# Adaptive-normalised transformer block with two attention groups and product-key experts

A Trainium2 kernel in Tile, and a series of changes to it. Each change is traced through the code, then its result is given.

The kernel normalises and modulates `x`, runs a neighbourhood and a dilated attention group of eight heads each, and then mixes 128 chunks of experts selected by product keys. Every weight block listed in `order` passes through `unit()`, which loads a `raw` tile and splits it into `hi` and `lo` F32R tiles, so that each product with it is formed from three matmuls. The list `order` fixes which weights each successive `unit()` call receives. TensorE accumulates in PSUM, which ScalarE and VectorE evacuate; these two and GpSimd share the work of normalising, taking softmaxes and selecting the top sixteen keys. Tile places the semaphores from the recorded reads and writes, and the pool slots bound how far loads run ahead.

## The inputs

The reference program's inputs, by name, type and shape:

~~~text
x: float32 [1, 256, 1024]
c: float32 [1, 1024]
ada_w: float32 [1, 1024, 6144]
ada_b: float32 [1, 6144]
norm1_g: float32 [1, 1024]
w_in: float32 [1, 1024, 3072]
na_rpb: float32 [1, 8, 15, 31]
out_norm_na_g: float32 [1, 512]
out_norm_dil_g: float32 [1, 512]
w_out: float32 [1, 1024, 1024]
norm2_g: float32 [1, 1024]
peer_wq: float32 [1, 1024, 2048]
peer_subkeys: float32 [1, 2, 128, 128]
peer_u: float32 [1, 16384, 1024]
peer_v: float32 [1, 16384, 1024]
final_g: float32 [1024]
~~~

## The kernel

This version passes the check below.

~~~python
import numpy as np
from contextlib import ExitStack
import concourse.bass as bass
import concourse.tile as tile
from concourse import mybir
F32 = mybir.dt.float32
F32R = mybir.dt.float32r
I32 = mybir.dt.int32
U32 = mybir.dt.uint32
AF = mybir.ActivationFunctionType
OP = mybir.AluOpType
AX = mybir.AxisListType
D = 1024
S = 256
HD = 64
NH = 8
NKEY = 128
TOPK = 16
NEXP = NKEY * NKEY
EPS = 1e-6
BIG = 1e30
LOW = -3e38
AHEAD = 28
BESIDE = 38
LEAD = 1
LATE = 2
E2AT = 0
HOLD = 1
GATE2 = 90
ENDLEAD = 2
LAST = 3
XV = 2
HV = 0
GIB = 8
WI = 'bbbbbbbb'
LEADS = (0, 1, 2, 2, 2, 2, 2, 2)
WARM = (3, 1)
QC = 4
WO = "bbbbbbbb"
KX = 'bbcc'
MASK = 0
CP = (4, 4, 4, 4, 4, 4, 9, 9)
NPAIR = 2
PRE = 2
KW = "cbcbcbcc"
KV = "bccc"
HEADS = ((), (0, 1), (2, 3), (4, 5), (6, 7), (8, 9), (10, 11), (12, 13), (14, 15), (), (), ())
ADA = (1, 1, 1, 1, 1, 1, 1, 1, 1, 1, 1, 1)
NP = 4
NB = [TOPK // (a + 1) for a in range(TOPK)]
START = [sum(NB[:a]) for a in range(TOPK)]
NCAND = sum(NB)
C_C, C_ADAB, C_N1, C_N2, C_ON = 0, 8, 56, 64, 72
NCOLS = 80
def body(tc, xT, cols, ada, w_in, e2, w_out, wq, sk, u, v, fg, const, dil, out, dump=None):
    nc = tc.nc
    with ExitStack() as top:
        P0 = top.enter_context(tc.tile_pool(name="p0", bufs=1))
        UN = top.enter_context(tc.tile_pool(name="units", bufs=4))
        DR = top.enter_context(tc.tile_pool(name="dr", bufs=1, space=bass.MemoryType.DRAM))
        PM = top.enter_context(tc.tile_pool(name="pm", bufs=2, space=bass.MemoryType.PSUM))
        def dmp(name, ap):
            if dump is not None and name in dump:
                nc.gpsimd.dma_start(dump[name], ap)
        def load(src):
            t = UN.tile([128, 1024], F32, tag="raw", name="raw")
            nc.sync.dma_start(t, src)
            return t
        def split(raw, eng):
            hi = UN.tile([128, 1024], F32R, tag="hi", name="hi")
            nc.scalar.activation(hi, raw, AF.Copy)
            lo = UN.tile([128, 1024], F32R, tag="lo", name="lo")
            eng.tensor_tensor(lo, raw, hi.bitcast(F32), op=OP.subtract)
            return hi, lo
        order = []
        for i in range(4):
            order += [(w_in[0, 2 * i + j], KW[2 * i + j]) for j in range(2)]
            extra = [(w_in[0, 8 + i], KV[i]), (w_in[1, i], KX[i])]
            at = len(order) - (i == 3)
            order[at:at] = extra
        rest = [w_in[1, 8 + i] for i in range(4)] + [w_in[1, 4 + 2 * i + w] for i in range(2) for w in range(2)]
        order += list(zip(rest, WI))
        order += [(w_out[g, i], WO[4 * g + i]) for g in range(2) for i in range(4)]
        order += [(wq[i], "c" if i < QC else "b") for i in range(16)]
        order += [(u[i], "b") for i in range(AHEAD + BESIDE)]
        order += [(v[i], "c") for i in range(AHEAD + BESIDE - 1)]
        for i in range(AHEAD + BESIDE - 1, NKEY - LAST):
            order += [(u[i + 1], "c"), (v[i], "c")]
        order += [(u[i], "c") for i in range(NKEY - LAST + 1, NKEY)]
        order += [(v[i], "c") for i in range(NKEY - LAST, NKEY)]
        ready = []
        taken = [0, 0]
        lead = [0]
        def unit():
            while len(ready) <= min(taken[0] + lead[0], len(order) - 1):
                src, kind = order[len(ready)]
                taken[1] += kind == "a"
                eng = nc.gpsimd if kind == "b" or kind == "a" and taken[1] % 2 else nc.vector
                ready.append(split(load(src), eng))
            taken[0] += 1
            return ready[taken[0] - 1]
        def mm3(ps, wh, wl, ah, al, first, last):
            nc.tensor.matmul(ps, wh, ah, start=first, stop=False)
            nc.tensor.matmul(ps, wh, al, start=False, stop=False)
            return nc.tensor.matmul(ps, wl, ah, start=False, stop=last)
        def mmT(ps, hl, act):
            h = hl[0].rearrange("p (k c) -> p k c", k=8)
            l = hl[1].rearrange("p (k c) -> p k c", k=8)
            for k in range(8):
                ins = mm3(ps, h[:, k, :], l[:, k, :], act[0][:, k, :], act[1][:, k, :], k == 0, k == 7)
            return ins
        col = P0.tile([128, NCOLS], F32)
        nc.sync.dma_start(col, cols)
        cst = P0.tile([128, 320], F32)
        ident, iota, mask = cst[:, 0:128], cst[:, 128:256], cst[:, 256:320]
        ones = P0.tile([128, 128], F32)
        nc.vector.memset(ones, 1.0)
        eps = P0.tile([128, 1], F32)
        nc.vector.memset(eps, EPS)
        half = P0.tile([128, 2], F32)
        nc.vector.memset(half, -0.5)
        mod = P0.tile([128, 6, 8], F32)
        def act_tiles(name):
            return tuple(P0.tile([128, 8, S], F32R, tag="h" + x, name=name + x) for x in "hl")
        x1d = DR.tile([2, 128, D], F32)
        g2d = DR.tile([8, 128], F32)
        sild = DR.tile([1, D], F32)
        iT = P0.tile([128, S], F32)
        jT = P0.tile([128, S], F32)
        gT = P0.tile([128, S], F32)
        def rstd(m, pool):
            r = pool.tile([128, 2], F32, name="rs", bufs=2)
            rstd.ins = nc.gpsimd.tensor_tensor(r, m, half, op=OP.pow).ins
            return r
        pre2 = top.enter_context(ExitStack())
        with ExitStack() as pre:
            PP = pre.enter_context(tc.tile_pool(name="pp", bufs=2, space=bass.MemoryType.PSUM))
            A = ExitStack()
            PA = A.enter_context(tc.tile_pool(name="pa", bufs=1))
            x_s = PA.tile([128, 8, S], F32)
            sq = PA.tile([128, 8, S], F32, tag="xd", name="sq1")
            zero = PA.tile([128, 512], F32, tag="xt", name="zero", bufs=2)
            nc.gpsimd.memset(zero, 0.0)
            nc.sync.dma_start(cst, const)
            sil = PA.tile([128, 8], F32)
            nc.scalar.activation(sil, col[:, C_C:C_C + 8], AF.Exp, scale=-1.0)
            nc.vector.tensor_scalar(sil, sil, 1.0, None, op0=OP.add)
            nc.vector.reciprocal(sil, sil)
            nc.vector.tensor_mul(sil, sil, col[:, C_C:C_C + 8])
            dg8 = PA.tile([128, 8, 128], F32, tag="e2s", name="dg8")
            nc.vector.tensor_tensor(dg8, ident[:, None, :].to_broadcast([128, 8, 128]), sil[:, :, None].to_broadcast([128, 8, 128]),
                                    op=OP.mult)
            silb = PA.tile([128, D], F32)
            for i in range(2):
                ps = PP.tile([128, 512], F32, tag="acc", name="silp")
                nc.tensor.matmul(ps, ones, dg8[:, 4 * i:4 * i + 4, :].rearrange("p k c -> p (k c)"), start=True, stop=True)
                nc.scalar.activation(silb[:, i * 512:(i + 1) * 512], ps, AF.Copy)
            gain0 = {s: PA.tile([128, 8], F32, name=f"gain0{s}") for s in (1, 4)}
            gain = {s: PA.tile([128, 8], F32, name=f"gain{s}") for s in (1, 4)}
            for s in gain0:
                nc.vector.tensor_scalar(gain0[s], col[:, C_ADAB + 8 * s:C_ADAB + 8 * s + 8], 1.0, None, op0=OP.add)
            def block_sum(s, k, raw):
                m = mod[:, s, k:k + 1]
                init = 0.0 if s in gain else col[:, C_ADAB + 8 * s + k:C_ADAB + 8 * s + k + 1]
                nc.vector.tensor_tensor_reduce(raw, raw, silb, 1.0, init, OP.mult, OP.add, m)
                if s in gain:
                    c = (C_N1 if s == 1 else C_N2) + k
                    nc.vector.tensor_scalar(gain[s][:, k:k + 1], m, gain0[s][:, k:k + 1], col[:, c:c + 1], op0=OP.add, op1=OP.mult)
            def load_pair(b, step, tag, n):
                raw = PA.tile([128, 2, D], F32, tag=tag, name="araw", bufs=n)
                nc.sync.dma_start(raw, bass.AP(tensor=ada.tensor, offset=ada.offset + b * 128 * D,
                                               ap=[[D, 128], [step * 128 * D, 2], [1, D]]))
                return raw
            raws = {}
            def load_first(k):
                raws[k] = load_pair(k, 8, *(("pair", NPAIR), ("pair", NPAIR), ("oTh", 1), ("oTl", 1), ("e2s", 1))[k % 5])
            def ada_unit(s, k):
                raw = load_pair(8 * s + 2 * k, 1, "pair", NPAIR)
                for i in range(2):
                    block_sum(s, 2 * k + i, raw[:, i, :])
            def warm(n):
                for i in range(n):
                    ps = PP.tile([128, 512], F32, tag="PT", name="warm")
                    nc.tensor.matmul(ps, ones, silb[:, 0:512], start=True, stop=True)
            def x1_square(b):
                t = PA.tile([128, S], F32, tag="p", name="xsq", bufs=NP)
                nc.scalar.activation(t, x_s[:, b, :], AF.Square)
                if b == 0:
                    x1_square.sum = t
                elif b < 7:
                    nc.vector.tensor_add(x1_square.sum, x1_square.sum, t)
                return t
            def x1_copy(b0):
                for T in range(2):
                    tp = PP.tile([128, 512], F32, tag="PT", name="xp")
                    for b in range(4):
                        nc.tensor.transpose(tp[:, b * 128:(b + 1) * 128], x_s[:, b0 + b, T * 128:(T + 1) * 128], ident)
                    xt = PA.tile([128, 512], F32, tag="xt", name="xt", bufs=2)
                    nc.scalar.activation(xt, tp, AF.Copy)
                    nc.scalar.dma_start(x1d[T, :, b0 * 128:(b0 + 4) * 128], xt)
            def spread(r, pool, tag, act=False):
                dg = PA.tile([128, 2, 128], F32, tag="dg", name="dg")
                ps = pool.tile([128, 512], F32, tag=tag, name="rps")
                if act:
                    for T in range(2):
                        nc.scalar.activation(dg[:, T, :], ident, AF.Copy, scale=r[:, T:T + 1])
                else:
                    nc.vector.tensor_tensor(dg, ident[:, None, :].to_broadcast([128, 2, 128]),
                                            r[:, :, None].to_broadcast([128, 2, 128]), op=OP.mult)
                nc.tensor.matmul(ps[:, :S], ones, dg.rearrange("p t c -> p (t c)"), start=True, stop=True)
                return ps[:, :S]
            def mean_sq(ssq, n):
                m = PA.tile([128, 2], F32, name="ms", bufs=2)
                for T in range(2):
                    nc.scalar.activation(m[:, T:T + 1], ssq[T], AF.Identity, scale=1.0 / n, bias=eps)
                return m
            def normed(rb, k, eng):
                eng.tensor_mul(xr[:, k, :], x_s[:, k, :], rb)
            def modulate(g, sh, dst, k, dve, eng):
                gk, b = g[:, k:k + 1], mod[:, sh, k:k + 1]
                t = PA.tile([128, S], F32, tag="t8", name="t8", bufs=4)
                hi = dst[0][:, k, :]
                nc.scalar.activation(hi, xr[:, k, :], AF.Identity, scale=gk, bias=b)
                if dve:
                    nc.vector.tensor_scalar(t, xr[:, k, :], gk, b, op0=OP.mult, op1=OP.add)
                else:
                    nc.scalar.activation(t, xr[:, k, :], AF.Identity, scale=gk, bias=b)
                eng.tensor_tensor(dst[1][:, k, :], t, hi.bitcast(F32), op=OP.subtract)
            xv = xT.rearrange("p (k t) -> p k t", k=8)
            for i in range(2):
                nc.sync.dma_start(x_s[:, 4 * i:4 * i + 4, :], xv[:, 4 * i:4 * i + 4, :])
            for k in range(PRE):
                load_first(k)
            def bank(pool, tag):
                t = pool.tile([128, 512], F32, tag=tag, name="qkp")
                nc.tensor.matmul(t, ones, zero, start=True, stop=False)
                return t
            qkp = [bank(PM, "mm"), bank(PM, "mm"), bank(PP, "PT"), bank(PP, "PT")]
            for i in range(2):
                nc.scalar.activation(sq[:, 4 * i:4 * i + 4, :], x_s[:, 4 * i:4 * i + 4, :], AF.Square)
                nc.vector.tensor_add(sq[:, 4 * i:4 * i + 2, :], sq[:, 4 * i:4 * i + 2, :], sq[:, 4 * i + 2:4 * i + 4, :])
            nc.vector.tensor_add(sq[:, 0:2, :], sq[:, 0:2, :], sq[:, 4:6, :])
            ssq = PP.tile([128, 256], F32, tag="S", name="ssq")
            for T in range(2):
                for i in range(2):
                    nc.tensor.matmul(ssq[:, T:T + 1], sq[:, i, T * 128:(T + 1) * 128], ones[:, 0:1], start=i == 0, stop=i == 1)
            rb = PA.tile([128, S], F32)
            rb_ins = nc.scalar.activation(rb, spread(rstd(mean_sq([ssq[:, T:T + 1] for T in range(2)], D), PA), PP, "acc", True), AF.Copy)
            with tc.issue_after(rstd.ins):
                nc.gpsimd.dma_start(sild, silb[0:1, :])
            xr = PA.tile([128, 8, S], F32, tag="xd", name="xr1")
            h1 = act_tiles("h1")
            q_s = [PA.tile([128, 4, S], F32, name=f"q{g}") for g in range(2)]
            k_s = [PA.tile([128, 4, S], F32, name=f"k{g}") for g in range(2)]
            v_s = [PA.tile([128, 2, 512], F32, name=f"v{g}") for g in range(2)]
            ada_left = [(s, k) for s in (2, 3, 4) for k in range(4)]
            def more_ada():
                if ada_left:
                    ada_unit(*ada_left.pop(0))
            def qk_out(g, which, b, ps):
                if which == 0:
                    nc.scalar.activation(q_s[g][:, b, :], ps, AF.Copy, scale=-HD ** -0.5)
                elif g == 0:
                    nc.vector.tensor_copy(k_s[g][:, b, :], ps)
                else:
                    nc.scalar.activation(k_s[g][:, b, :], ps, AF.Copy)
            def qk_unit(g, which, b):
                hl = unit()
                ps = PM.tile([128, 512], F32, tag="mm", name="ps")
                mmT(ps[:, :S], hl, h1)
                qk_out(g, which, b, ps[:, :S])
            def slices(k, ps, w):
                for c in range(w[0].shape[1] // 128):
                    o = ps[c // 2][:, c % 2 * S:(c % 2 + 1) * S]
                    for x, a in ((0, 0), (0, 1), (1, 0)):
                        nc.tensor.matmul(o, w[x][:, c * 128:(c + 1) * 128], h1[a][:, k, :], start=False,
                                         stop=k == 7 and c % 2 == 1 and x == 1)
                    yield
            def x_unit(i):
                hl = unit()
                if i == 0:
                    xp.extend([bank(PP, "S"), bank(PP, "S")])
                for kk in range(2):
                    for _ in slices(2 * i + kk, xp, [t[:, kk * 512:(kk + 1) * 512] for t in hl]):
                        pass
            xp = []
            def qk_slice(k, hl):
                for c, _ in enumerate(slices(k, qkp, hl)):
                    if c == CP[k]:
                        next_block(k + 2)
            vps = {}
            def v_unit(g, b):
                hl = unit()
                if b == 0:
                    vps[g] = [(PM if g else PP).tile([128, 512], F32, tag="mm" if g else "acc", name="vps") for _ in range(2)]
                for kk in range(2):
                    for T in range(2):
                        a = [h1[x][:, 2 * b + kk, T * 128:(T + 1) * 128] for x in range(2)]
                        w = [hl[x][:, kk * 512:(kk + 1) * 512] for x in range(2)]
                        mm3(vps[g][T], a[0], a[1], w[0], w[1], b == 0 and kk == 0, b == 3 and kk == 1)
                if b == 3:
                    nc.scalar.activation(v_s[g][:, 0, :], vps[g][0], AF.Copy)
                    nc.vector.tensor_copy(v_s[g][:, 1, :], vps[g][1])
            osb = {}
            probs = {}
            def att_scores(g, h):
                o = (h % 2) * 64
                ri = PA.tile([128, 2], F32, tag="ri", name="ri", bufs=4)
                ps = []
                for T in range(2):
                    sp = PP.tile([128, 256], F32, tag="S", name="sp")
                    nc.tensor.matmul(sp, q_s[g][o:o + 64, h // 2, T * 128:(T + 1) * 128], k_s[g][o:o + 64, h // 2, :],
                                     start=True, stop=True)
                    if g == 0:
                        bias = e2s[:, h, 2 - 2 * T:6 - 2 * T, :].rearrange("p s k -> p (s k)")
                    else:
                        bias = dls[:, h, 128 - 128 * T:384 - 128 * T]
                    st = PA.tile([128, 256], F32, tag="st", name="st", bufs=3)
                    mn = PA.tile([128, 1], F32, tag="mn", name="mn", bufs=4)
                    nc.vector.tensor_tensor_reduce(st, sp, bias, 1.0, 3e38, OP.add, OP.min, mn)
                    p = PA.tile([128, 256], F32, tag="p", name="p", bufs=NP)
                    nc.scalar.activation(p, st, AF.Exp, scale=-1.0, bias=mn, accum_out=ri[:, T:T + 1])
                    ps.append(p)
                probs[g, h] = ps, ri
            def att_turn(g, h):
                ps, ri = probs[g, h]
                pT = PP.tile([128, 2, 2, 128], F32, tag="PT", name="pTp")
                for T in range(2):
                    for b in range(2):
                        nc.tensor.transpose(pT[:, b, T, :], ps[T][:, b * 128:(b + 1) * 128], ident)
                pts = PA.tile([128, 2, 2, 128], F32, tag="pts", name="pts", bufs=2)
                nc.scalar.activation(pts, pT, AF.Copy)
                nc.vector.reciprocal(ri, ri)
                probs[g, h] = pts, ri
            def att_values(g, h):
                pts, ri = probs.pop((g, h))
                if h == 0:
                    osb[g] = PA.tile([128, 2, 512], F32, name=f"os{g}")
                op = PP.tile([128, 2, HD], F32, tag="acc", name="op")
                for T in range(2):
                    for b in range(2):
                        nc.tensor.matmul(op[:, T, :], pts[:, b, T, :], v_s[g][:, b, h * HD:(h + 1) * HD],
                                         start=b == 0, stop=b == 1)
                nc.vector.tensor_tensor(osb[g][:, :, h * HD:(h + 1) * HD], op, ri[:, :, None].to_broadcast([128, 2, HD]),
                                        op=OP.mult)
            oT = (PA.tile([128, 8, S], F32R, tag="oTh", name="oTh"), PA.tile([128, 8, S], F32R, tag="oTl", name="oTl"))
            def att_block(g, b):
                tp = PP.tile([128, 512], F32, tag="PT", name="tp")
                for T in range(2):
                    nc.tensor.transpose(tp[:, T * 128:(T + 1) * 128], osb[g][:, T, b * 128:(b + 1) * 128], ident)
                gn = col[:, C_ON + 4 * g + b:C_ON + 4 * g + b + 1]
                hi = oT[0][:, 4 * g + b, :]
                nc.scalar.activation(hi, tp[:, :S], AF.Copy, scale=gn)
                nc.vector.scalar_tensor_tensor(oT[1][:, 4 * g + b, :], tp[:, :S], gn, hi.bitcast(F32),
                                               op0=OP.mult, op1=OP.subtract)
            rbs = {}
            def att_norm(g):
                sq = PA.tile([128, 2], F32, tag="osq", name="osq")
                scr = PA.tile([128, 512], F32, tag="scr", name="scr")
                for T in range(2):
                    nc.scalar.activation(scr, osb[g][:, T, :], AF.Square, accum_out=sq[:, T:T + 1])
                rbs[g] = PA.tile([128, S], F32, name=f"rb{g}")
                ps = spread(rstd(mean_sq([sq[:, T:T + 1] for T in range(2)], 512), PA), PP, "acc")
                nc.scalar.activation(rbs[g], ps, AF.Copy)
            def wo_unit(g, c2):
                hl = unit()
                hv = [t.rearrange("p (k c) -> p k c", k=4) for t in hl]
                for cc in range(2):
                    ps = PM.tile([128, 512], F32, tag="mm", name="ps")
                    for k in range(4):
                        mm3(ps[:, :S], hv[0][:, k, cc * 128:(cc + 1) * 128], hv[1][:, k, cc * 128:(cc + 1) * 128],
                            oT[0][:, 4 * g + k, :], oT[1][:, 4 * g + k, :], k == 0, k == 3)
                    b = 2 * c2 + cc
                    t = PA.tile([128, S], F32, tag="t8", name="yt", bufs=4)
                    nc.vector.tensor_mul(t, ps[:, :S], rbs[g])
                    nc.vector.scalar_tensor_tensor(x_s[:, b, :], t, mod[:, 2, b:b + 1], x_s[:, b, :],
                                                   op0=OP.mult, op1=OP.add)
            def next_block(k):
                for s in range(2):
                    block_sum(s, k, raws[k][:, s, :])
                normed(rb, k, nc.vector if k < XV else nc.gpsimd)
                modulate(gain[1], 0, h1, k, False, nc.vector if k < HV else nc.gpsimd)
            next_block(0)
            next_block(1)
            for k in range(8):
                lead[0] = LEADS[k]
                with tc.issue_after(rb_ins.ins):
                    hl = unit() if k < 7 else None
                if k + PRE < 8:
                    load_first(k + PRE)
                if k == 7:
                    v_unit(0, 3)
                    x_unit(3)
                    hl = unit()
                qk_slice(k, hl)
                if k % 2 and k < 7:
                    v_unit(0, k // 2)
                    x_unit(k // 2)
            e2s = PA.tile([128, NH, 6, 64], F32, tag="e2s", name="e2s")
            e3 = e2s.rearrange("p h s k -> p (h s) k")
            lead[0] = LEAD
            for c in range(8):
                qk_out(0, c // 4, c % 4, qkp[c // 2][:, c % 2 * S:(c % 2 + 1) * S])
            for c in range(4):
                qk_out(1, c // 2, c % 2, xp[c // 2][:, c % 2 * S:(c % 2 + 1) * S])
            dmp("h1", h1[0].bitcast(F32))
            steps = [lambda i=i: v_unit(1, i) for i in range(4)]
            steps += [lambda i=i, w=w: qk_unit(1, w, i) for i in range(2, 4) for w in range(2)]
            steps += [lambda i=i: wo_unit(0, i) for i in range(4)]
            queue = [h for hs in HEADS for h in hs]
            at = {h: i for i, hs in enumerate(HEADS) for h in hs}
            for i in range(len(steps)):
                if i == E2AT:
                    nc.sync.dma_start(e2s, e2.rearrange("p (h s k) -> p h s k", h=NH, s=6))
                steps[i]()
                for n in range(ADA[i]):
                    more_ada()
                if i == MASK:
                    nc.vector.tensor_tensor(e3, mask[:, None, :].to_broadcast([128, NH * 6, 64]), e3, op=OP.subtract)
                for d, stage in ((0, att_scores), (1, att_turn), (2, att_values), (3, att_block)):
                    for h in queue:
                        if at[h] + d == i and (d < 3 or h % 2):
                            stage(h // 8, h % 8 if d < 3 else h % 8 // 2)
                            if d == 2 and h % 8 == 7:
                                att_norm(h // 8)
                            if d == 0 and h == 7:
                                dls = PA.tile([128, NH, 384], F32, tag="xd", name="dls")
                                nc.sync.dma_start(dls, dil.rearrange("p (h s) -> p h s", h=NH))
            att_block(1, 3)
            while ada_left:
                more_ada()
            dmp("oT", oT[0].bitcast(F32))
            for i in range(4):
                wo_unit(1, i)
                for b in (2 * i, 2 * i + 1):
                    last = x1_square(b)
                if i == 1:
                    x1_copy(0)
            ssq = [PP.tile([128, 512], F32, tag="acc", name="ssq2") for _ in range(2)]
            for n, t in enumerate((x1_square.sum, last)):
                for T in range(2):
                    nc.tensor.matmul(ssq[T][:, 0:1], t[:, T * 128:(T + 1) * 128], ones[:, 0:1], start=n == 0, stop=n == 1)
            m = mean_sq([ssq[T][:, 0:1] for T in range(2)], D)
            x1_copy(4)
            warm(WARM[0])
            dmp("x1T", x_s)
            rb = spread(rstd(m, PA), PP, "S")
            warm(WARM[1])
            h2 = act_tiles("h2")
            xr = PA.tile([128, 8, S], F32, tag="xd", name="xr2")
            for k in range(8):
                normed(rb, k, nc.vector)
                modulate(gain[4], 3, h2, k, True, nc.gpsimd if k % 2 else nc.vector)
            dmp("h2", h2[0].bitcast(F32))
            A.close()
            GAP = top.enter_context(tc.tile_pool(name="gap", bufs=1))
            GA = GAP.tile([128, AHEAD, S], F32)
            WK = top.enter_context(tc.tile_pool(name="wk", bufs=2))
            mm_ins = {}
            def u_chunk(i):
                hl = unit()
                ps = PM.tile([128, 512], F32, tag="mm", name="ps")
                mm_ins[i] = mmT(ps[:, :S], hl, h2).ins
                return ps
            B = ExitStack()
            PB = B.enter_context(tc.tile_pool(name="pb", bufs=1))
            def query():
                return PB.tile([128, S], F32, tag="qt", name="qt", bufs=3)
            qts = {(0, 0): query()}
            sks = PB.tile([128, 2, NKEY], F32)
            nc.sync.dma_start(sks, sk.rearrange("p (a n) -> p a n", a=2))
            tv = PB.tile([128, 2, 2, NH, TOPK], F32)
            ti = PB.tile([128, 2, 2, NH, TOPK], U32)
            tf = PB.tile([128, 2, 2, NH, TOPK], F32)
            def top16(vals, idx, src, scr):
                nc.vector.max(vals[:, 0:8], src)
                nc.vector.max_index(idx[:, 0:8], vals[:, 0:8], src)
                nc.vector.match_replace(scr, vals[:, 0:8], src, LOW)
                nc.vector.max(vals[:, 8:16], scr)
                nc.vector.max_index(idx[:, 8:16], vals[:, 8:16], scr)
            scores = {}
            def q_unit(h, p):
                hl = unit()
                ps = PM.tile([128, 512], F32, tag="mm", name="ps")
                mmT(ps[:, :S], hl, h2)
                if (h, p) not in qts:
                    qts[h, p] = query()
                nc.scalar.activation(qts[h, p], ps[:, :S], AF.Copy)
            def score(h, p):
                qt = qts.pop((h, p))
                sp = PP.tile([128, 2, NKEY], F32, tag="S", name="scp")
                for T in range(2):
                    nc.tensor.matmul(sp[:, T, :], qt[:, T * 128:(T + 1) * 128], sks[:, p, :], start=True, stop=True)
                ss = PB.tile([128, 2, NKEY], F32, tag="ss", name="ss", bufs=16)
                nc.scalar.activation(ss, sp, AF.Copy)
                scores[h, p] = ss
            def best_keys(h):
                for p in range(2):
                    for T in range(2):
                        s2 = PB.tile([128, NKEY], F32, tag="s2", name="s2", bufs=2)
                        top16(tv[:, T, p, h, :], ti[:, T, p, h, :], scores[h, p][:, T, :], s2)
            cv = PB.tile([128, 2, NH, NCAND], F32)
            ci = PB.tile([128, 2, NH, NCAND], F32)
            bv = PB.tile([128, 2, NH, TOPK], F32)
            bi = PB.tile([128, 2, NH, TOPK], U32)
            bf = PB.tile([128, 2, NH, TOPK], F32)
            idf = PB.tile([128, 2, NH, TOPK], F32)
            def pairs(dst, t, T, hs, n):
                for a0, a1 in ((0, 1), (1, 2), (2, 3), (3, 4), (4, 5), (5, 8), (8, 16)):
                    nb = NB[a0]
                    w = a1 - a0
                    s0 = START[a0]
                    o = dst[:, T, hs, s0:s0 + w * nb].rearrange("p h (a b) -> p h a b", a=w)
                    nc.vector.tensor_tensor(o, t[:, T, 0, hs, a0:a1, None].to_broadcast([128, n, w, nb]),
                                            t[:, T, 1, hs, None, 0:nb].to_broadcast([128, n, w, nb]), op=OP.add)
            def candidates(h0, n):
                hs = slice(h0, h0 + n)
                for T in range(2):
                    nc.vector.tensor_scalar(tf[:, T, 0, hs, :], ti[:, T, 0, hs, :], float(NKEY), None, op0=OP.mult)
                    nc.vector.tensor_copy(tf[:, T, 1, hs, :], ti[:, T, 1, hs, :])
                    pairs(cv, tv, T, hs, n)
                    pairs(ci, tf, T, hs, n)
                    for h in range(h0, h0 + n):
                        s2 = PB.tile([128, NCAND], F32, tag="c2", name="c2", bufs=2)
                        top16(bv[:, T, h, :], bi[:, T, h, :], cv[:, T, h, :], s2)
                    nc.vector.tensor_copy(bf[:, T, hs, :], bi[:, T, hs, :])
                    for h in range(h0, h0 + n):
                        eq = PB.tile([128, TOPK, NCAND], F32, tag="eq", name="eq", bufs=2)
                        nc.vector.tensor_tensor(eq, bf[:, T, h, :, None].to_broadcast([128, TOPK, NCAND]),
                                                iota[:, None, 0:NCAND].to_broadcast([128, TOPK, NCAND]), op=OP.is_equal)
                        nc.vector.tensor_tensor(eq, eq, ci[:, T, h, None, :].to_broadcast([128, TOPK, NCAND]), op=OP.mult)
                        nc.vector.tensor_reduce(idf[:, T, h, :], eq, axis=AX.X, op=OP.add)
            def finish_routing(after):
                gt = PB.tile([128, 2, NH, TOPK], F32)
                gs = PB.tile([128, 2, NH], F32)
                nc.vector.tensor_tensor(gt, bv, bv[:, :, :, 0:1].to_broadcast([128, 2, NH, TOPK]), op=OP.subtract)
                with tc.issue_after(after):
                    nc.scalar.activation(gt, gt, AF.Exp)
                nc.vector.tensor_reduce(gs, gt, axis=AX.X, op=OP.add)
                nc.vector.reciprocal(gs, gs)
                nc.vector.tensor_tensor(gt, gt, gs[:, :, :, None].to_broadcast([128, 2, NH, TOPK]), op=OP.mult)
                idi = PB.tile([128, 2, 128], I32)
                nc.vector.tensor_copy(idi, idf.rearrange("p t h k -> p t (h k)"))
                ii = PB.tile([128, 2, 2, 128], I32)
                nc.vector.tensor_scalar(ii[:, 0], idi, 7, None, op0=OP.logical_shift_right)
                nc.vector.tensor_scalar(ii[:, 1], idi, 127, None, op0=OP.bitwise_and)
                fi = PB.tile([128, 2, 2, 128], F32)
                nc.vector.tensor_copy(fi, ii)
                for src, dst in ((fi[:, 0], iT), (fi[:, 1], jT), (gt.rearrange("p t h k -> p t (h k)"), gT)):
                    tp = PP.tile([128, 2, 128], F32, tag="PT", name="rtp")
                    for T in range(2):
                        with tc.issue_after(mm_ins[AHEAD - LATE - 1]):
                            nc.tensor.transpose(tp[:, T, :], src[:, T, :], ident)
                    nc.vector.tensor_copy(dst, tp.rearrange("p a b -> p (a b)"))
            def look_ahead(i):
                ps = u_chunk(i)
                return nc.scalar.activation(GA[:, i, :], ps[:, :S], AF.Gelu)
            for h in range(NH):
                for p in range(2):
                    with tc.issue_after(rstd.ins):
                        q_unit(h, p)
                    if h or p:
                        score(*divmod(2 * h + p - 1, 2))
            score(NH - 1, 1)
            for h in range(NH):
                best_keys(h)
                if h % 2:
                    candidates(h - 1, 2)
            for i in range(AHEAD - LATE):
                ins = look_ahead(i)
            finish_routing(ins.ins)
            for i in range(AHEAD - LATE, AHEAD):
                look_ahead(i)
            dmp("iT", iT)
            dmp("jT", jT)
            dmp("gT", gT)
            B.close()
        GBP = top.enter_context(tc.tile_pool(name="gbp", bufs=1))
        GB = GBP.tile([128, NKEY - AHEAD, S], F32)
        def cell(i, t0, t1):
            return GA[:, i, t0:t1] if i < AHEAD else GB[:, i - AHEAD, t0:t1]
        done = AHEAD
        PG = pre2.enter_context(tc.tile_pool(name="pg", bufs=2, space=bass.MemoryType.PSUM))
        for n in range(S // 4):
            t0 = 4 * n
            gp = PG.tile([128, 4, NKEY], F32, tag="g", name="gp")
            jm = WK.tile([128, 4, 128], F32, tag="wx", name="jm", bufs=4)
            nc.vector.tensor_tensor(jm, iota[:, None, :].to_broadcast([128, 4, 128]),
                                    jT[:, t0:t0 + 4, None].to_broadcast([128, 4, 128]), op=OP.is_equal)
            gi = WK.tile([128, 4, 128], F32, tag="wx", name="gi", bufs=4)
            for t in range(t0, t0 + 4):
                nc.vector.tensor_scalar(gi[:, t - t0, :], iota, iT[:, t:t + 1], gT[:, t:t + 1], op0=OP.is_equal, op1=OP.mult)
                nc.tensor.matmul(gp[:, t - t0, :], jm[:, t - t0, :], gi[:, t - t0, :], start=True, stop=True)
            gv = gp.rearrange("p t i -> p i t")
            ga = GA[:, :, t0:t0 + 4]
            nc.vector.tensor_tensor(ga, gv[:, 0:AHEAD, :], ga, op=OP.mult)
            m = done - AHEAD
            if m:
                gb = GB[:, 0:m, t0:t0 + 4]
                nc.vector.tensor_tensor(gb, gv[:, AHEAD:done, :], gb, op=OP.mult)
            nc.scalar.activation(GB[:, m:, t0:t0 + 4], gv[:, done:, :], AF.Copy)
            while done - AHEAD < (BESIDE if t0 + 4 == S else (n + 1) * (BESIDE - HOLD) // (S // 4)):
                te = t0 + 4
                ps = u_chunk(done)
                w = WK.tile([128, S], F32, tag="w", name="w")
                nc.scalar.activation(w[:, :te], ps[:, :te], AF.Gelu)
                nc.vector.tensor_mul(cell(done, 0, te), w[:, :te], cell(done, 0, te))
                if te < S:
                    nc.scalar.activation(cell(done, te, S), ps[:, te:S], AF.Gelu)
                done += 1
        with tc.tile_pool(name="py", bufs=1, space=bass.MemoryType.PSUM) as PY:
            yp = [[PY.tile([128, 512], F32, name=f"y{T}{f}") for f in range(2)] for T in range(2)]
            W = {}
            def gated(i):
                if i < done:
                    w = cell(i, 0, S)
                else:
                    ps = u_chunk(i)
                    w = WK.tile([128, S], F32, tag="w", name="w")
                    nc.scalar.activation(w, ps[:, :S], AF.Gelu)
                    nc.vector.tensor_mul(w, w, cell(i, 0, S))
                wx = WK.tile([128, 2, S], F32R, tag="wx", name="wx", bufs=4)
                wh, wl = wx[:, 0, :], wx[:, 1, :]
                nc.scalar.activation(wh, w, AF.Copy)
                nc.vector.tensor_sub(wl, w, wh.bitcast(F32))
                W[i] = (wh, wl)
            def give(i, hl, T, f):
                ts, fs = slice(T * 128, (T + 1) * 128), slice(f * 512, (f + 1) * 512)
                wh, wl = W[i]
                mm3(yp[T][f], wh[:, ts], wl[:, ts], hl[0][:, fs], hl[1][:, fs], i == 0, i == NKEY - 1)
            def row(t):
                return bass.AP(tensor=t.tensor, offset=t.offset, ap=[[0, 128], [1, D]])
            def used(n):
                return GA[:, 4 * n:4 * n + 4, :].rearrange("p a t -> p (a t)")
            def gate2(k):
                if k == 0:
                    nc.sync.dma_start(used(0), row(sild))
                if k < 8:
                    nc.sync.dma_start(used(1 + k % 2), ada[(40 + k) * 128:(41 + k) * 128, :])
                if k:
                    raw, c = used(1 + (k - 1) % 2), C_ADAB + 40 + k - 1
                    nc.vector.tensor_tensor_reduce(raw, raw, used(0), 1.0, col[:, c:c + 1], OP.mult, OP.add, mod[:, 5, k - 1:k])
                if k == 8:
                    gp = PG.tile([128, 512], F32, tag="g", name="gp2")
                    nc.tensor.transpose(gp[0:8, 0:128], mod[:, 5, :], ident)
                    g2r = WK.tile([8, 128], F32, tag="w", name="g2r")
                    nc.scalar.activation(g2r, gp[0:8, 0:128], AF.Copy)
                    nc.gpsimd.dma_start(g2d, g2r)
            gated(0)
            for i in range(NKEY - LAST):
                gated(i + 1)
                if i >= GATE2 and (i - GATE2) % 3 == 0 and (i - GATE2) // 3 < 9:
                    gate2((i - GATE2) // 3)
                hl = unit()
                for T in range(2):
                    for f in range(2):
                        give(i, hl, T, f)
            lead[0] = ENDLEAD
            for i in range(NKEY - LAST + 1, NKEY):
                gated(i)
            hls = [unit() for i in range(LAST)]
            for T in range(2):
                for f in range(2):
                    for i in range(LAST):
                        give(NKEY - LAST + i, hls[i], T, f)
            g2b, fgb = load(row(g2d)), load(row(fg))
            ssq = WK.tile([128, 2, 2], F32, name="fssq")
            m = WK.tile([128, 2], F32, name="fms")
            r = WK.tile([128, 2], F32, name="frs")
            x1 = [load(x1d[T]) for T in range(2)]
            ys = [UN.tile([128, D], F32, tag="hi", name="yo") for T in range(2)]
            def scale_out(T, f):
                fs = slice(f * 512, (f + 1) * 512)
                if f == 0:
                    nc.scalar.activation(ys[T][:, fs], ys[T][:, fs], AF.Copy, scale=r[:, T:T + 1])
                else:
                    (nc.vector if T else nc.gpsimd).tensor_scalar(ys[T][:, fs], ys[T][:, fs], r[:, T:T + 1], None, op0=OP.mult)
                nc.sync.dma_start(out[T * 128:(T + 1) * 128, fs], ys[T][:, fs])
            for T in range(2):
                y = ys[T]
                scr = UN.tile([128, D], F32, tag="lo", name="scr")
                for f in range(2):
                    fs = slice(f * 512, (f + 1) * 512)
                    nc.vector.tensor_tensor(y[:, fs], yp[T][f], g2b[:, fs], op=OP.mult)
                    nc.vector.tensor_add(y[:, fs], y[:, fs], x1[T][:, fs])
                    nc.scalar.activation(scr[:, fs], y[:, fs], AF.Square, scale=D ** -0.5, accum_out=ssq[:, T, f:f + 1])
                nc.vector.tensor_scalar(m[:, T:T + 1], ssq[:, T, 0:1], ssq[:, T, 1:2], EPS, op0=OP.add, op1=OP.add)
                nc.gpsimd.tensor_tensor(r[:, T:T + 1], m[:, T:T + 1], half[:, 0:1], op=OP.pow)
                for f in range(2):
                    fs = slice(f * 512, (f + 1) * 512)
                    (nc.vector if T else nc.gpsimd).tensor_mul(y[:, fs], y[:, fs], fgb[:, fs])
                if T == 0:
                    scale_out(0, 1)
            scale_out(0, 0)
            for f in (1, 0):
                scale_out(1, f)
def constants():
    c = np.arange(128)
    const = np.zeros((128, 320), np.float32)
    const[:, 0:128] = np.eye(128)
    const[:, 128:256] = np.arange(128)
    c0 = np.clip(c % 64 - 8, 0, 64 - 16)[:, None]
    kc = np.arange(64)[None, :]
    const[:, 256:320] = np.where((kc >= c0) & (kc < c0 + 16), 0.0, BIG)
    d = np.abs(np.arange(384)[None, :] - 128 - c[:, None])
    m = (d <= 64).astype(np.float64) + (d % 4 == 0) + (d % 16 == 0)
    lm = np.log(np.maximum(m, 1.0))
    dil = np.empty((128, NH, 384), np.float32)
    for h in range(NH):
        dil[:, h, :] = np.where(m > 0, 2.0 ** -(h + 1) * d - lm, BIG)
    return const, dil.reshape(128, NH * 384)
def _t_units(w, n):
    return np.ascontiguousarray(w.reshape(8, 128, n, 128).transpose(2, 1, 0, 3)).reshape(n, 128, 1024)
def layout(x, c, ada_w, ada_b, norm1_g, w_in, na_rpb, out_norm_na_g, out_norm_dil_g,
           w_out, norm2_g, peer_wq, peer_subkeys, peer_u, peer_v, final_g):
    A = np.ascontiguousarray
    x, c, ada_w, ada_b, norm1_g, w_in, na_rpb, out_norm_na_g, out_norm_dil_g, w_out, norm2_g, peer_wq, peer_subkeys, \
        peer_u, peer_v, final_g = (np.asarray(a) for a in (
            x, c, ada_w, ada_b, norm1_g, w_in, na_rpb, out_norm_na_g, out_norm_dil_g, w_out, norm2_g, peer_wq,
            peer_subkeys, peer_u, peer_v, final_g))
    a = {}
    a["xT"] = A(x[0].T.reshape(8, 128, S).transpose(1, 0, 2)).reshape(128, 8 * S)
    cl = [c[0], ada_b[0], norm1_g[0], norm2_g[0], out_norm_na_g[0], out_norm_dil_g[0]]
    a["cols"] = A(np.concatenate([z.reshape(-1, 128).T for z in cl], axis=1))
    a["ada"] = A(ada_w[0].T)
    wi = []
    for g in range(2):
        b = g * 1536
        vw = w_in[0][:, b + 1024:b + 1536].reshape(4, 2, 128, 512).transpose(0, 2, 1, 3).reshape(4, 128, 1024)
        qk = w_in[0][:, b:b + 1024]
        if g:
            xw = np.concatenate([qk[:, 0:256], qk[:, 512:768]], axis=1).reshape(4, 2, 128, 512).transpose(0, 2, 1, 3).reshape(4, 128, 1024)
            qk = np.concatenate([xw, _t_units(qk, 8)[[2, 6, 3, 7]]], axis=0)
        wi.append(np.concatenate([qk.reshape(8, 128, 1024), vw], axis=0))
    a["w_in"] = A(np.stack(wi))
    rp = np.zeros((NH, 7, 127), np.float32)
    rp[:, :, 48:79] = na_rpb[0][:, 4:11, :]
    e2 = np.empty((2, 64, NH, 6, 64), np.float32)
    for r2 in range(2):
        for cc in range(64):
            e2[r2, cc] = rp[:, 1 - r2:7 - r2, 63 - cc:127 - cc]
    a["e2"] = e2.reshape(128, NH * 6 * 64)
    a["w_out"] = A(w_out[0].reshape(2, 4, 128, 4, 256).transpose(0, 3, 2, 1, 4)).reshape(2, 4, 128, 1024)
    a["wq"] = _t_units(peer_wq[0], 16)
    a["sk"] = A(peer_subkeys[0].transpose(2, 0, 1)).reshape(128, 2 * NKEY)
    a["u"] = A(peer_u[0].reshape(NKEY, 128, 8, 128).transpose(0, 3, 2, 1)).reshape(NKEY, 128, 1024)
    a["v"] = A(peer_v[0].reshape(NKEY, 128, 1024))
    a["fg"] = A(final_g[None, :])
    a["const"], a["dil"] = constants()
    return a
def kernel(**inputs):
    import concourse.bacc as bacc
    from concourse.bass_utils import run_bass_kernel_spmd
    nc = bacc.Bacc("TRN2", target_bir_lowering=False, num_devices=1)
    arrays, args = {}, {}
    for name, a in layout(**inputs).items():
        arrays["in_" + name] = a
        args[name] = nc.dram_tensor("in_" + name, a.shape, mybir.dt.from_np(a.dtype), kind="ExternalInput").ap()
    args["out"] = nc.dram_tensor("out_0", (S, D), F32, kind="ExternalOutput").ap()
    with tile.TileContext(nc) as tc:
        body(tc, **args)
    r = run_bass_kernel_spmd(nc, [arrays], core_ids=[0])
    return np.asarray(r.results[0]["out_0"]).reshape(1, S, D)
~~~

## The check

Each version is built for the chip and then run in the instruction-level simulator with its race detector on. The run must end, and the outputs must be finite and agree with the reference within bounds. A version can fail by a data race (a PSUM bank conflict among them), a semaphore race, a deadlock, NaN or inf, wrong values, a read of memory that it has not written, or a refusal by the build. The simulator fills memory that was never written with NaN and refuses most reads of bytes that still belong to an earlier tile. Tile gives a tile its slot at its first write; tiles of one tag take their slots in the order in which the code first writes them, while other ready work may be reordered; a deadlock over slots is found when the kernel is built.

## Change 1, to the kernel above

~~~diff
--- before.py
+++ after.py
@@ -56,7 +56,7 @@
     nc = tc.nc
     with ExitStack() as top:
         P0 = top.enter_context(tc.tile_pool(name="p0", bufs=1))
-        UN = top.enter_context(tc.tile_pool(name="units", bufs=4))
+        UN = top.enter_context(tc.tile_pool(name="units", bufs=1))
         DR = top.enter_context(tc.tile_pool(name="dr", bufs=1, space=bass.MemoryType.DRAM))
         PM = top.enter_context(tc.tile_pool(name="pm", bufs=2, space=bass.MemoryType.PSUM))
         def dmp(name, ap):
~~~

The change cuts the `units` pool from four buffers to one, so each of the tags `raw`, `hi` and `lo` has a single slot. Two things are to be checked: whether the three `unit()` results in `hls` can be held together until the closing `give` calls have read them, and whether `g2b`, `fgb` and both `x1` tiles can be live together under `raw`.

`hls = [unit() for i in range(LAST)]` returns three `hi`/`lo` pairs, and the loops call `give` twelve times, three on each of the four `yp` banks. Inside a bank the rows 125, 126 and 127 accumulate in turn; nothing orders one bank behind another. All four `give` calls on row 125 can therefore run, free its pair and let row 126 be split, then row 127. The three are never held together, and reordering of ready work makes that harmless.

`g2b` fills the only `raw` slot, and `fgb`, the next `raw` tile written, waits for it. `g2b` is freed after four `nc.vector.tensor_tensor(y[:, fs], yp[T][f], g2b[:, fs], op=OP.mult)`, and the two with T = 1 write `ys[1]`. That tile needs the only `hi` slot, held by `ys[0]`. `ys[0]` is freed by the stores in `scale_out`, which follow its multiplication by `fgb`. So `fgb` waits for `g2b`, `g2b` for `ys[1]`, `ys[1]` for `ys[0]`, and `ys[0]` for `fgb`. The circle closes and the build deadlocks.

Verdict: it deadlocks.

Result: the version deadlocked.

~~~text
DeadlockException: Deadlock detected!
Tile raw_11081 (needed by I-11082, InstDMACopy from kernel.py::67) is waiting for a slot of tag 'raw' (without tag= or offset=, a tile's tag is its name) of pool 'units' (bufs=1); all of that tag's slots are held by raw_11079.
Tile yo_11091 (needed by I-11106, InstTensorTensor from kernel.py::684) is waiting for a slot of tag 'hi' of pool 'units' (bufs=1); all of that tag's slots are held by yo_11090.
If the tiles on a line above must be live at the same time, raise bufs= for their tag or give some of them another tag.
  line 760, in kernel: with tile.TileContext(nc) as tc:
~~~

## Change 2, to the kernel above

~~~diff
--- before.py
+++ after.py
@@ -483,8 +483,7 @@
                 hl = unit()
                 ps = PM.tile([128, 512], F32, tag="mm", name="ps")
                 mmT(ps[:, :S], hl, h2)
-                if (h, p) not in qts:
-                    qts[h, p] = query()
+                qts[h, p] = PB.tile([128, S], F32, tag="qt", name="qt", bufs=3)
                 nc.scalar.activation(qts[h, p], ps[:, :S], AF.Copy)
             def score(h, p):
                 qt = qts.pop((h, p))
@@ -599,7 +598,7 @@
                 gb = GB[:, 0:m, t0:t0 + 4]
                 nc.vector.tensor_tensor(gb, gv[:, AHEAD:done, :], gb, op=OP.mult)
             nc.scalar.activation(GB[:, m:, t0:t0 + 4], gv[:, done:, :], AF.Copy)
-            while done - AHEAD < (BESIDE if t0 + 4 == S else (n + 1) * (BESIDE - HOLD) // (S // 4)):
+            while (done - AHEAD) * (S // 4) < (n + 1) * BESIDE:
                 te = t0 + 4
                 ps = u_chunk(done)
                 w = WK.tile([128, S], F32, tag="w", name="w")
@@ -629,18 +628,17 @@
                 wh, wl = W[i]
                 mm3(yp[T][f], wh[:, ts], wl[:, ts], hl[0][:, fs], hl[1][:, fs], i == 0, i == NKEY - 1)
             def row(t):
-                return bass.AP(tensor=t.tensor, offset=t.offset, ap=[[0, 128], [1, D]])
-            def used(n):
-                return GA[:, 4 * n:4 * n + 4, :].rearrange("p a t -> p (a t)")
+                return load(bass.AP(tensor=t.tensor, offset=t.offset, ap=[[0, 128], [1, D]]))
             def gate2(k):
                 if k == 0:
-                    nc.sync.dma_start(used(0), row(sild))
+                    gate2.sil = row(sild)
+                if k:
+                    c = C_ADAB + 40 + k - 1
+                    nc.vector.tensor_tensor_reduce(gate2.raw, gate2.raw, gate2.sil, 1.0, col[:, c:c + 1], OP.mult, OP.add,
+                                                   mod[:, 5, k - 1:k])
                 if k < 8:
-                    nc.sync.dma_start(used(1 + k % 2), ada[(40 + k) * 128:(41 + k) * 128, :])
-                if k:
-                    raw, c = used(1 + (k - 1) % 2), C_ADAB + 40 + k - 1
-                    nc.vector.tensor_tensor_reduce(raw, raw, used(0), 1.0, col[:, c:c + 1], OP.mult, OP.add, mod[:, 5, k - 1:k])
-                if k == 8:
+                    gate2.raw = load(ada[(40 + k) * 128:(41 + k) * 128, :])
+                else:
                     gp = PG.tile([128, 512], F32, tag="g", name="gp2")
                     nc.tensor.transpose(gp[0:8, 0:128], mod[:, 5, :], ident)
                     g2r = WK.tile([8, 128], F32, tag="w", name="g2r")
~~~

The change makes `q_unit` always allocate its own `qt` tile, alters the pacing of the `BESIDE` loop, and moves `gate2`'s operands from `GA` into `raw` tiles loaded by `row` and `load`. Two things are to be checked: whether the `raw` slots suffice while `gate2.sil` and `gate2.raw` stay live between units, and whether `load(row(g2d))` and `load(row(fg))` still deliver those rows.

`gate2` runs at i = 90, 93, up to 114, with k from 0 to 8. `gate2.sil` keeps one `raw` slot until the reduce of k = 8. Each `gate2.raw` keeps one until the next call's `tensor_tensor_reduce`, which stands before the next `load` and needs no unit. The remaining slots serve units, whose `raw` tiles are freed by `split`; `split` waits for `hi` and `lo` slots that matmuls free, and none of these reads `gate2`'s result. Four slots suffice without a circle.

`row` now returns a loaded 128 by 1024 tile, so `load(row(g2d))` copies that tile into a second `raw` tile, and `fg` goes the same way. Each staging tile is free once its copy has read it. The live set becomes `g2b`, `fgb` and two `x1` tiles: four tiles, four slots, unchanged contents.

The unused `query()` tile is never written and takes no slot. The loop `(done - AHEAD) * (S // 4) < (n + 1) * BESIDE` leaves `done` at 66 after n = 63, matching the 66 leading `u` units in `order`.

Verdict: it passes the check.

Result: the version passed the check.

## Change 3, on top of change 2

~~~diff
--- before.py
+++ after.py
@@ -25,7 +25,6 @@
 LEAD = 1
 LATE = 2
 E2AT = 0
-HOLD = 1
 GATE2 = 90
 ENDLEAD = 2
 LAST = 3
@@ -198,15 +197,11 @@
                     xt = PA.tile([128, 512], F32, tag="xt", name="xt", bufs=2)
                     nc.scalar.activation(xt, tp, AF.Copy)
                     nc.scalar.dma_start(x1d[T, :, b0 * 128:(b0 + 4) * 128], xt)
-            def spread(r, pool, tag, act=False):
+            def spread(r, pool, tag):
                 dg = PA.tile([128, 2, 128], F32, tag="dg", name="dg")
                 ps = pool.tile([128, 512], F32, tag=tag, name="rps")
-                if act:
-                    for T in range(2):
-                        nc.scalar.activation(dg[:, T, :], ident, AF.Copy, scale=r[:, T:T + 1])
-                else:
-                    nc.vector.tensor_tensor(dg, ident[:, None, :].to_broadcast([128, 2, 128]),
-                                            r[:, :, None].to_broadcast([128, 2, 128]), op=OP.mult)
+                nc.vector.tensor_tensor(dg, ident[:, None, :].to_broadcast([128, 2, 128]), r[:, :, None].to_broadcast([128, 2, 128]),
+                                        op=OP.mult)
                 nc.tensor.matmul(ps[:, :S], ones, dg.rearrange("p t c -> p (t c)"), start=True, stop=True)
                 return ps[:, :S]
             def mean_sq(ssq, n):
@@ -245,9 +240,7 @@
                 for i in range(2):
                     nc.tensor.matmul(ssq[:, T:T + 1], sq[:, i, T * 128:(T + 1) * 128], ones[:, 0:1], start=i == 0, stop=i == 1)
             rb = PA.tile([128, S], F32)
-            rb_ins = nc.scalar.activation(rb, spread(rstd(mean_sq([ssq[:, T:T + 1] for T in range(2)], D), PA), PP, "acc", True), AF.Copy)
-            with tc.issue_after(rstd.ins):
-                nc.gpsimd.dma_start(sild, silb[0:1, :])
+            nc.scalar.activation(rb, spread(rstd(mean_sq([ssq[:, T:T + 1] for T in range(2)], D), PA), PP, "acc"), AF.Copy)
             xr = PA.tile([128, 8, S], F32, tag="xd", name="xr1")
             h1 = act_tiles("h1")
             q_s = [PA.tile([128, 4, S], F32, name=f"q{g}") for g in range(2)]
@@ -378,14 +371,13 @@
             def next_block(k):
                 for s in range(2):
                     block_sum(s, k, raws[k][:, s, :])
-                normed(rb, k, nc.vector if k < XV else nc.gpsimd)
-                modulate(gain[1], 0, h1, k, False, nc.vector if k < HV else nc.gpsimd)
+                normed(rb, k, nc.gpsimd)
+                modulate(gain[1], 0, h1, k, False, nc.gpsimd)
             next_block(0)
             next_block(1)
             for k in range(8):
                 lead[0] = LEADS[k]
-                with tc.issue_after(rb_ins.ins):
-                    hl = unit() if k < 7 else None
+                hl = unit() if k < 7 else None
                 if k + PRE < 8:
                     load_first(k + PRE)
                 if k == 7:
@@ -483,7 +475,8 @@
                 hl = unit()
                 ps = PM.tile([128, 512], F32, tag="mm", name="ps")
                 mmT(ps[:, :S], hl, h2)
-                qts[h, p] = PB.tile([128, S], F32, tag="qt", name="qt", bufs=3)
+                if (h, p) not in qts:
+                    qts[h, p] = query()
                 nc.scalar.activation(qts[h, p], ps[:, :S], AF.Copy)
             def score(h, p):
                 qt = qts.pop((h, p))
@@ -647,8 +640,8 @@
             gated(0)
             for i in range(NKEY - LAST):
                 gated(i + 1)
-                if i >= GATE2 and (i - GATE2) % 3 == 0 and (i - GATE2) // 3 < 9:
-                    gate2((i - GATE2) // 3)
+                if GATE2 <= i <= GATE2 + 8:
+                    gate2(i - GATE2)
                 hl = unit()
                 for T in range(2):
                     for f in range(2):
@@ -661,7 +654,7 @@
                 for f in range(2):
                     for i in range(LAST):
                         give(NKEY - LAST + i, hls[i], T, f)
-            g2b, fgb = load(row(g2d)), load(row(fg))
+            g2b, fgb = row(g2d), row(fg)
             ssq = WK.tile([128, 2, 2], F32, name="fssq")
             m = WK.tile([128, 2], F32, name="fms")
             r = WK.tile([128, 2], F32, name="frs")
~~~

The change simplifies `spread`, drops the `issue_after` blocks around `rstd.ins` and `rb_ins.ins` in the first phase, moves early work to GpSimd, restores the use of `query()` in `q_unit`, and runs `gate2` on nine consecutive iterations. Two things are to be checked: whether the `raw` slots suffice for `gate2.sil`, `gate2.raw` and the units on consecutive iterations, and whether `sild` holds the `silb` row when `gate2` loads it.

`gate2` now runs at i = 90 to 98, with k from 0 to 8. `gate2.sil` holds one `raw` slot throughout, and `gate2.raw` holds one until the next call's reduce, which is written before the next `load`. The other slots go to the two units of each iteration, freed by `split` with no dependence on `gate2`. At the end `g2b`, `fgb` and two `x1` tiles fill exactly four slots, so the slots suffice.

`sild` is `DR.tile([1, D], F32)`. In the version it starts from, its store is `nc.gpsimd.dma_start(sild, silb[0:1, :])` under `with tc.issue_after(rstd.ins):`, and the diff deletes both lines. The name then remains only in its allocation and in `gate2.sil = row(sild)`.

`silb` is still computed for `block_sum` and `warm`, but its row never reaches HBM. At k = 0 the pattern `[[0, 128], [1, D]]` reads that row 128 times, 1024 elements each. Every element comes from memory the run has not written, so the load brings in NaN throughout.

Verdict: it produces NaN or inf.

Result: the version produced NaN or inf.

~~~text
NonfiniteError: sild_78 has 131072 nan elements, 100%
~~~

## Change 4, on top of change 2

~~~diff
--- before.py
+++ after.py
@@ -25,12 +25,9 @@
 LEAD = 1
 LATE = 2
 E2AT = 0
-HOLD = 1
 GATE2 = 90
 ENDLEAD = 2
 LAST = 3
-XV = 2
-HV = 0
 GIB = 8
 WI = 'bbbbbbbb'
 LEADS = (0, 1, 2, 2, 2, 2, 2, 2)
@@ -155,6 +152,7 @@
                 ps = PP.tile([128, 512], F32, tag="acc", name="silp")
                 nc.tensor.matmul(ps, ones, dg8[:, 4 * i:4 * i + 4, :].rearrange("p k c -> p (k c)"), start=True, stop=True)
                 nc.scalar.activation(silb[:, i * 512:(i + 1) * 512], ps, AF.Copy)
+            nc.gpsimd.dma_start(sild, silb[0:1, :])
             gain0 = {s: PA.tile([128, 8], F32, name=f"gain0{s}") for s in (1, 4)}
             gain = {s: PA.tile([128, 8], F32, name=f"gain{s}") for s in (1, 4)}
             for s in gain0:
@@ -198,15 +196,11 @@
                     xt = PA.tile([128, 512], F32, tag="xt", name="xt", bufs=2)
                     nc.scalar.activation(xt, tp, AF.Copy)
                     nc.scalar.dma_start(x1d[T, :, b0 * 128:(b0 + 4) * 128], xt)
-            def spread(r, pool, tag, act=False):
+            def spread(r, pool, tag):
                 dg = PA.tile([128, 2, 128], F32, tag="dg", name="dg")
                 ps = pool.tile([128, 512], F32, tag=tag, name="rps")
-                if act:
-                    for T in range(2):
-                        nc.scalar.activation(dg[:, T, :], ident, AF.Copy, scale=r[:, T:T + 1])
-                else:
-                    nc.vector.tensor_tensor(dg, ident[:, None, :].to_broadcast([128, 2, 128]),
-                                            r[:, :, None].to_broadcast([128, 2, 128]), op=OP.mult)
+                nc.vector.tensor_tensor(dg, ident[:, None, :].to_broadcast([128, 2, 128]), r[:, :, None].to_broadcast([128, 2, 128]),
+                                        op=OP.mult)
                 nc.tensor.matmul(ps[:, :S], ones, dg.rearrange("p t c -> p (t c)"), start=True, stop=True)
                 return ps[:, :S]
             def mean_sq(ssq, n):
@@ -245,9 +239,7 @@
                 for i in range(2):
                     nc.tensor.matmul(ssq[:, T:T + 1], sq[:, i, T * 128:(T + 1) * 128], ones[:, 0:1], start=i == 0, stop=i == 1)
             rb = PA.tile([128, S], F32)
-            rb_ins = nc.scalar.activation(rb, spread(rstd(mean_sq([ssq[:, T:T + 1] for T in range(2)], D), PA), PP, "acc", True), AF.Copy)
-            with tc.issue_after(rstd.ins):
-                nc.gpsimd.dma_start(sild, silb[0:1, :])
+            nc.scalar.activation(rb, spread(rstd(mean_sq([ssq[:, T:T + 1] for T in range(2)], D), PA), PP, "acc"), AF.Copy)
             xr = PA.tile([128, 8, S], F32, tag="xd", name="xr1")
             h1 = act_tiles("h1")
             q_s = [PA.tile([128, 4, S], F32, name=f"q{g}") for g in range(2)]
@@ -378,14 +370,13 @@
             def next_block(k):
                 for s in range(2):
                     block_sum(s, k, raws[k][:, s, :])
-                normed(rb, k, nc.vector if k < XV else nc.gpsimd)
-                modulate(gain[1], 0, h1, k, False, nc.vector if k < HV else nc.gpsimd)
+                normed(rb, k, nc.gpsimd)
+                modulate(gain[1], 0, h1, k, False, nc.gpsimd)
             next_block(0)
             next_block(1)
             for k in range(8):
                 lead[0] = LEADS[k]
-                with tc.issue_after(rb_ins.ins):
-                    hl = unit() if k < 7 else None
+                hl = unit() if k < 7 else None
                 if k + PRE < 8:
                     load_first(k + PRE)
                 if k == 7:
@@ -464,9 +455,6 @@
                 return ps
             B = ExitStack()
             PB = B.enter_context(tc.tile_pool(name="pb", bufs=1))
-            def query():
-                return PB.tile([128, S], F32, tag="qt", name="qt", bufs=3)
-            qts = {(0, 0): query()}
             sks = PB.tile([128, 2, NKEY], F32)
             nc.sync.dma_start(sks, sk.rearrange("p (a n) -> p a n", a=2))
             tv = PB.tile([128, 2, 2, NH, TOPK], F32)
@@ -479,6 +467,7 @@
                 nc.vector.max(vals[:, 8:16], scr)
                 nc.vector.max_index(idx[:, 8:16], vals[:, 8:16], scr)
             scores = {}
+            qts = {}
             def q_unit(h, p):
                 hl = unit()
                 ps = PM.tile([128, 512], F32, tag="mm", name="ps")
@@ -647,8 +636,8 @@
             gated(0)
             for i in range(NKEY - LAST):
                 gated(i + 1)
-                if i >= GATE2 and (i - GATE2) % 3 == 0 and (i - GATE2) // 3 < 9:
-                    gate2((i - GATE2) // 3)
+                if GATE2 <= i <= GATE2 + 8:
+                    gate2(i - GATE2)
                 hl = unit()
                 for T in range(2):
                     for f in range(2):
@@ -661,7 +650,7 @@
                 for f in range(2):
                     for i in range(LAST):
                         give(NKEY - LAST + i, hls[i], T, f)
-            g2b, fgb = load(row(g2d)), load(row(fg))
+            g2b, fgb = row(g2d), row(fg)
             ssq = WK.tile([128, 2, 2], F32, name="fssq")
             m = WK.tile([128, 2], F32, name="fms")
             r = WK.tile([128, 2], F32, name="frs")
~~~

The change issues the `sild` store right after `silb` is computed, simplifies `spread`, moves the first two `normed` calls of `next_block` to GpSimd, removes `query()`, and runs `gate2` on consecutive iterations. Two things are to be checked: whether `sild` receives the complete `silb` row before `gate2` reads it, and whether the `raw` slots suffice for `gate2.sil`, `gate2.raw` and the interleaved units.

Each pass of the `silp` loop multiplies `ones` by half of `dg8`, so all 128 partitions receive the same 512 values; two activations then fill `silb` columns 0 to 511 and 512 to 1023. `nc.gpsimd.dma_start(sild, silb[0:1, :])` stands after both and reads all 1024, so Tile orders it behind both. `row(sild)` is in turn a recorded reader of that store. The Trainium skill, "DMA: Bandwidth & Descriptors", states that the full completion count means all data landed, so the wait delivers the whole row.

`gate2` runs at i = 90 to 98. `gate2.sil` takes one `raw` slot and `gate2.raw` one, freed by the next call's reduce before the next `load`; units use the rest, and `split` frees them independently. Finally `g2b`, `fgb` and two `x1` tiles make four for four slots.

The work that `next_block` now gives to GpSimd reads `x_s`, `rb`, `xr`'s derived `t` and `hi`, all in SBUF; ScalarE has already copied the PSUM result of `spread` into `rb`. `qts` starts empty and `q_unit` fills each entry before `score` pops it.

Verdict: it passes the check.

Result: the version passed the check.

## Change 5, on top of change 4

~~~diff
--- before.py
+++ after.py
@@ -29,20 +29,19 @@
 ENDLEAD = 2
 LAST = 3
 GIB = 8
-WI = 'bbbbbbbb'
+WI = 'bbbbbbbbbbbb'
 LEADS = (0, 1, 2, 2, 2, 2, 2, 2)
 WARM = (3, 1)
 QC = 4
 WO = "bbbbbbbb"
-KX = 'bbcc'
-MASK = 0
+KX = 8
 CP = (4, 4, 4, 4, 4, 4, 9, 9)
 NPAIR = 2
 PRE = 2
 KW = "cbcbcbcc"
 KV = "bccc"
-HEADS = ((), (0, 1), (2, 3), (4, 5), (6, 7), (8, 9), (10, 11), (12, 13), (14, 15), (), (), ())
-ADA = (1, 1, 1, 1, 1, 1, 1, 1, 1, 1, 1, 1)
+HEADS = ((), (), (0,), (1,), (2,), (3,), (4, 5), (6, 7), (8, 9), (10, 11), (12, 13), (14, 15), (), (), (), ())
+ADA = (1, 1, 0, 1, 1, 1, 1, 1, 1, 1, 1, 1, 1, 0, 0, 0)
 NP = 4
 NB = [TOPK // (a + 1) for a in range(TOPK)]
 START = [sum(NB[:a]) for a in range(TOPK)]
@@ -72,10 +71,10 @@
         order = []
         for i in range(4):
             order += [(w_in[0, 2 * i + j], KW[2 * i + j]) for j in range(2)]
-            extra = [(w_in[0, 8 + i], KV[i]), (w_in[1, i], KX[i])]
-            at = len(order) - (i == 3)
-            order[at:at] = extra
-        rest = [w_in[1, 8 + i] for i in range(4)] + [w_in[1, 4 + 2 * i + w] for i in range(2) for w in range(2)]
+            order.insert(len(order) - (i == 3), (w_in[0, 8 + i], KV[i]))
+        rest = [w_in[1, 4 * w + i] for i in range(2) for w in range(2)]
+        rest += [w_in[1, 8 + i] for i in range(4)]
+        rest += [w_in[1, 4 * w + i] for i in range(2, 4) for w in range(2)]
         order += list(zip(rest, WI))
         order += [(w_out[g, i], WO[4 * g + i]) for g in range(2) for i in range(4)]
         order += [(wq[i], "c" if i < QC else "b") for i in range(16)]
@@ -225,11 +224,9 @@
                 nc.sync.dma_start(x_s[:, 4 * i:4 * i + 4, :], xv[:, 4 * i:4 * i + 4, :])
             for k in range(PRE):
                 load_first(k)
-            def bank(pool, tag):
-                t = pool.tile([128, 512], F32, tag=tag, name="qkp")
+            qkp = [(PM if i < 2 else PP).tile([128, 512], F32, tag="mm" if i < 2 else "PT", name="qkp") for i in range(4)]
+            for t in qkp:
                 nc.tensor.matmul(t, ones, zero, start=True, stop=False)
-                return t
-            qkp = [bank(PM, "mm"), bank(PM, "mm"), bank(PP, "PT"), bank(PP, "PT")]
             for i in range(2):
                 nc.scalar.activation(sq[:, 4 * i:4 * i + 4, :], x_s[:, 4 * i:4 * i + 4, :], AF.Square)
                 nc.vector.tensor_add(sq[:, 4 * i:4 * i + 2, :], sq[:, 4 * i:4 * i + 2, :], sq[:, 4 * i + 2:4 * i + 4, :])
@@ -261,25 +258,14 @@
                 ps = PM.tile([128, 512], F32, tag="mm", name="ps")
                 mmT(ps[:, :S], hl, h1)
                 qk_out(g, which, b, ps[:, :S])
-            def slices(k, ps, w):
-                for c in range(w[0].shape[1] // 128):
-                    o = ps[c // 2][:, c % 2 * S:(c % 2 + 1) * S]
-                    for x, a in ((0, 0), (0, 1), (1, 0)):
-                        nc.tensor.matmul(o, w[x][:, c * 128:(c + 1) * 128], h1[a][:, k, :], start=False,
-                                         stop=k == 7 and c % 2 == 1 and x == 1)
-                    yield
-            def x_unit(i):
-                hl = unit()
-                if i == 0:
-                    xp.extend([bank(PP, "S"), bank(PP, "S")])
-                for kk in range(2):
-                    for _ in slices(2 * i + kk, xp, [t[:, kk * 512:(kk + 1) * 512] for t in hl]):
-                        pass
-            xp = []
             def qk_slice(k, hl):
-                for c, _ in enumerate(slices(k, qkp, hl)):
+                for c in range(8):
                     if c == CP[k]:
                         next_block(k + 2)
+                    cs = slice(c * 128, (c + 1) * 128)
+                    ps = qkp[c // 2][:, c % 2 * S:(c % 2 + 1) * S]
+                    for w, a in ((0, 0), (0, 1), (1, 0)):
+                        nc.tensor.matmul(ps, hl[w][:, cs], h1[a][:, k, :], start=False, stop=k == 7 and c % 2 == 1 and w == 1)
             vps = {}
             def v_unit(g, b):
                 hl = unit()
@@ -370,7 +356,7 @@
             def next_block(k):
                 for s in range(2):
                     block_sum(s, k, raws[k][:, s, :])
-                normed(rb, k, nc.gpsimd)
+                normed(rb, k, nc.gpsimd if k < KX else nc.vector)
                 modulate(gain[1], 0, h1, k, False, nc.gpsimd)
             next_block(0)
             next_block(1)
@@ -381,21 +367,18 @@
                     load_first(k + PRE)
                 if k == 7:
                     v_unit(0, 3)
-                    x_unit(3)
                     hl = unit()
                 qk_slice(k, hl)
                 if k % 2 and k < 7:
                     v_unit(0, k // 2)
-                    x_unit(k // 2)
             e2s = PA.tile([128, NH, 6, 64], F32, tag="e2s", name="e2s")
             e3 = e2s.rearrange("p h s k -> p (h s) k")
             lead[0] = LEAD
             for c in range(8):
                 qk_out(0, c // 4, c % 4, qkp[c // 2][:, c % 2 * S:(c % 2 + 1) * S])
-            for c in range(4):
-                qk_out(1, c // 2, c % 2, xp[c // 2][:, c % 2 * S:(c % 2 + 1) * S])
             dmp("h1", h1[0].bitcast(F32))
-            steps = [lambda i=i: v_unit(1, i) for i in range(4)]
+            steps = [lambda i=i, w=w: qk_unit(1, w, i) for i in range(2) for w in range(2)]
+            steps += [lambda i=i: v_unit(1, i) for i in range(4)]
             steps += [lambda i=i, w=w: qk_unit(1, w, i) for i in range(2, 4) for w in range(2)]
             steps += [lambda i=i: wo_unit(0, i) for i in range(4)]
             queue = [h for hs in HEADS for h in hs]
@@ -406,7 +389,7 @@
                 steps[i]()
                 for n in range(ADA[i]):
                     more_ada()
-                if i == MASK:
+                if i == 1:
                     nc.vector.tensor_tensor(e3, mask[:, None, :].to_broadcast([128, NH * 6, 64]), e3, op=OP.subtract)
                 for d, stage in ((0, att_scores), (1, att_turn), (2, att_values), (3, att_block)):
                     for h in queue:
@@ -715,10 +698,7 @@
         b = g * 1536
         vw = w_in[0][:, b + 1024:b + 1536].reshape(4, 2, 128, 512).transpose(0, 2, 1, 3).reshape(4, 128, 1024)
         qk = w_in[0][:, b:b + 1024]
-        if g:
-            xw = np.concatenate([qk[:, 0:256], qk[:, 512:768]], axis=1).reshape(4, 2, 128, 512).transpose(0, 2, 1, 3).reshape(4, 128, 1024)
-            qk = np.concatenate([xw, _t_units(qk, 8)[[2, 6, 3, 7]]], axis=0)
-        wi.append(np.concatenate([qk.reshape(8, 128, 1024), vw], axis=0))
+        wi.append(np.concatenate([_t_units(qk, 8) if g else qk.reshape(8, 128, 1024), vw], axis=0))
     a["w_in"] = A(np.stack(wi))
     rp = np.zeros((NH, 7, 127), np.float32)
     rp[:, :, 48:79] = na_rpb[0][:, 4:11, :]
~~~

The change removes `x_unit`, computes group 1's first query and key blocks with `qk_unit`, and extends `steps`, `HEADS` and `ADA` to sixteen entries with a matching `w_in` layout. Two things are to be checked: whether `order` and the `w_in` layout give each `unit()` call the weights it expects, and whether every attention stage follows the steps producing its `q_s`, `k_s` and `v_s`.

For group 0 `order` holds slices 0, 1, value 0, slices 2, 3, value 1, slices 4, 5, value 2, slice 6, value 3, slice 7. The k loop takes exactly these, since k = 7 calls `v_unit(0, 3)` before `unit()`. `rest` gives group 1 indices 0, 4, 1, 5, then 8 to 11, then 2, 6, 3, 7: twelve entries against twelve letters of `WI`, so `zip` drops none. `_t_units(qk, 8)` puts query blocks at 0 to 3 and key blocks at 4 to 7, so `w_in[1, 4 * w + i]` is what `qk_unit(1, w, i)` expects.

`steps`, `HEADS` and `ADA` have sixteen entries each, and `ADA` sums to the twelve units of `ada_left`. Group 0's operands exist before step 0, and the mask at step 1 precedes head 0 at step 2. Group 1's blocks 0 to 3 are complete after steps 1, 3, 9 and 11; their heads score at 8, 9, 10 and 11, each after `steps[i]()`. `v_s[1]` is written at step 7 and first read at step 10. Head 7 reaches `att_block` at step 10, before `wo_unit(0, 0)` at step 12.

Verdict: it passes the check.

Result: the version passed the check.
